# A change to a kernel

A Trainium2 kernel in raw Bass. Each change is traced through the code before it is run; then its result is given, and at the end why.

## The inputs

From the reference program:

~~~python
D_MODEL = 1024
BATCH = 1
SEQ = 256
DEPTH = 2
DEC_BATCH = 8
DEC_SEQ = 8
PAST_LEN = 1024
PAGE_SIZE = 128
H_A = 6
H_B = 6
H_C = 4
N_HEADS_TOT = H_A + H_B + H_C
D_HEAD = D_MODEL // N_HEADS_TOT
D_MIX = N_HEADS_TOT * D_HEAD
D_C = D_HEAD // 2
H_IDX = 8
D_IDX = D_HEAD
TOPK_MAX = 256
DIL_CFG = ((128, 1), (512, 4), (2048, 16))
A_WIN = 2048
N_BUCKETS = 32
MAX_DIST = 128
D_FF = 4 * D_MODEL
Q_BLOCK = 128
DN_ALPHA = (2 * DEPTH) ** 0.25
DN_BETA = (8 * DEPTH) ** -0.25
LN_EPS = 1e-5
PROJ_SIZES = (H_A * D_HEAD, H_A * D_HEAD, H_A * D_HEAD,
              H_B * D_HEAD, H_B * D_HEAD, H_B * D_HEAD,
              H_IDX * D_IDX, D_IDX, H_IDX,
              H_C * 2 * D_C, H_C * 2 * D_C, H_C * 2 * D_C)
N_IN = sum(PROJ_SIZES)
kernel_name = 'hybrid_dilated_dsa_diff_decoder'
~~~

The reference program's inputs, by name, type and shape:

~~~text
x_prompt: float32 [1, 256, 1024]
x_sample: float32 [8, 8, 1024]
cache_a_k: float32 [2, 8, 1024, 6, 64]
cache_a_v: float32 [2, 8, 1024, 6, 64]
cache_b_k: float32 [2, 80, 128, 6, 64]
cache_b_v: float32 [2, 80, 128, 6, 64]
cache_b_ik: float32 [2, 80, 128, 64]
cache_c_k: float32 [2, 80, 128, 4, 2, 32]
cache_c_v: float32 [2, 80, 128, 4, 64]
page_table: int32 [8, 8]
c_prompt: float32 [1, 1024]
c_sample: float32 [8, 1024]
rel_bias: float32 [32, 16]
w_ada_mix: float32 [2, 1024, 3072]
b_ada_mix: float32 [2, 3072]
w_in: float32 [2, 1024, 3656]
lam: float32 [2, 4, 32]
subln_g: float32 [2, 64]
w_o: float32 [2, 1024, 1024]
ln1_g: float32 [2, 1024]
ln1_b: float32 [2, 1024]
w_ada_mlp: float32 [2, 1024, 3072]
b_ada_mlp: float32 [2, 3072]
w_up: float32 [2, 1024, 4096]
w_down: float32 [2, 4096, 1024]
ln2_g: float32 [2, 1024]
ln2_b: float32 [2, 1024]
~~~

## The kernel

This version passes the check below. Parts that the changes do not touch are left out, as marked.

~~~python
import math
from contextlib import ExitStack
import numpy as np
import concourse.bass as bass
from concourse import mybir
F32 = mybir.dt.float32
BF16 = mybir.dt.bfloat16
I32 = mybir.dt.int32
ALU = mybir.AluOpType
ACT = mybir.ActivationFunctionType
AX_X = mybir.AxisListType.X
ds = bass.ds
P = 128
D = 1024
KD = D // P
DEPTH = 2
# ... lines 17 to 20 left out
T = TP + TS
# ... lines 22 to 42 left out
NZ = 22
VA, VB, VC = 0, 384, 768
KIWI = DH + HI
ADA_T, V_T, FEAT_T, WO_T, UP_T, DOWN_T = 24, 8, 20, 8, 32, 32
RING = 4
V_AT = ADA_T
FEAT_AT = V_AT + V_T
ADA2_AT = FEAT_AT + FEAT_T
WO_AT = ADA2_AT + ADA_T
UP_AT = WO_AT + WO_T
DOWN_AT = UP_AT + UP_T
TILES = DOWN_AT + DOWN_T
AT = {"mix": 0, "v": V_AT, "feat": FEAT_AT, "mlp": ADA2_AT, "wo": WO_AT, "up": UP_AT, "down": DOWN_AT}
def some(kind, l, first, last):
    return [(kind, l, i) for i in range(first, last)]
def weave(dense, ada):
    out, taken = [], 0
    for n, d in enumerate(dense):
        upto = len(ada) // 2 * (n + 1) // len(dense) * 2
        out += [d, *ada[taken:upto]]
        taken = upto
    return out
INDEXED = [QI + i for i in range(4)]
FEATS = [QA, QA + 1, QA + 2, KA, KA + 1, KA + 2, QC, KC]
LATE = [QC + 1, KC + 1, QB, QB + 1, QB + 2, KB, KB + 1, KB + 2]
MADE = INDEXED + [KI, WI] + FEATS + LATE
# ... lines 69 to 79 stand in the diff
START = [2, 1]
DOTS = [{6: 2, 7: 2, 8: 3, 9: 3, 10: 3, 11: 3}, {5: 2, 6: 2, 7: 2, 8: 2, 9: 2, 10: 3, 11: 3}]
def dots_behind(l, n):
    upto = [sum(c for m, c in DOTS[l].items() if m < x) for x in (n, n + 1)]
    return range(*upto)
FIRST = [t for q in (0, 2, 1, 3) for t in some("mix", 0, 4 * q, 4 * q + 4)]
INDEX = [[("feat", l, m) for m in INDEXED] for l in range(DEPTH)]
PROJ = [proj_tiles(l) for l in range(DEPTH)]
MID = [[("feat", l, m) for m in LATE] for l in range(DEPTH)]
HOMED = (3, 4, 5)
RINGED = [[t for i, t in enumerate(MID[l]) if i not in HOMED] for l in range(DEPTH)]
# ... lines 91 to 98 stand in the diff
G = 32
RC = 2 * G
A_W = NPG * HA * DH
ROW = 1024
K_AT, CK_AT, CV_AT, V_AT_ = 0, NPG * 384, NPG * 512, NPG * 640
SLOT = NPG * ROW
CHECKED = "every page number was checked where the indexer's keys of the first layer were loaded"
UNITS = 2 * NB
ITEMS = 16
PAGES = NPG * 16
PAIRS = NB // 2
HALF = PAST // 2
WIDTH = HALF + NT
P_ADA, P_LN, P_SUB, P_NLAM, P_COEF = 0, 48, 80, 81, 82
NPAR = 83
AT_O = [0, 1, 2, 4, 5, 6, 3, 7]
class Signal:
    def __init__(self, sem, per, depth=0, each=1):
        self.sem, self.per, self.each, self.spare = sem, per, each, depth * each
# ... lines 118 to 133 left out
def program(nc, a, out):
    ctx = ExitStack()
    with ctx:
        def sb(name, shape, dt=F32):
            return ctx.enter_context(nc.sbuf_tensor(name, shape, dt))
        def sem(name):
            return ctx.enter_context(nc.semaphore(name))
# ... lines 141 to 143 left out
        zT = sb("zT", [P, NZ, T])
# ... lines 145 to 148 left out
        ring = sb("ring", [P, RING, KD, P])
# ... lines 150 to 152 left out
        big = sb("big", [P, 2 * SLOT])
        kv = big[:, :].rearrange("p (s w) -> p s w", s=2)
# ... lines 155 to 157 left out
        uT = big[:, 0:FF // P * T].rearrange("p (m t) -> p m t", t=T)
        adarow = sb("adarow", [P, 512])
        PTi = adarow
        onehot = big[0:34, 0:NDIST]
        distb = big[0:H, 2048:2048 + NDIST]
        qs = sb("qs", [P, 2, P])
        qi = sb("qi", [P, PAIRS, 2, HI * NT])
        wall = sb("wall", [P, PAIRS, TS])
        rnew = sb("rnew", [P, PAIRS * NT])
        S = sb("S", [P, 2, L])
        znew = sb("znew", [P, 2 * (TS - NT) + NT])
        ptbuf = sb("ptbuf", [P, 9 * P])
        PT = ptbuf[:, :].rearrange("p (j r) -> p j r", j=9)
        osb = sb("osb", [P, P])
        workbuf = sb("workbuf", [P, 2 * WIDTH])
        work, scores = workbuf[:, 0:WIDTH], workbuf[:, WIDTH:2 * WIDTH]
        low, high = slice(0, TS), slice(TS, P)
        ahead = [x.rearrange("p (k m) -> p k m", k=KD)
                 for m in range(6) for x in (big[:, KD * P * (4 + m):KD * P * (5 + m)],
# ... lines 177 to 182 stand in the diff
        late_home = {i: x.rearrange("p (k m) -> p k m", k=KD) for i, x in zip(HOMED, (
            wkibuf[:, 0:KD * P], zT[:, QI:QI + 4, :].rearrange("p z t -> p (z t)")[:, 0:KD * P],
            oT[:, 4:8, :].rearrange("p k t -> p (k t)")[:, 0:KD * P]))}
        ik = [x[:, 0:PAST].rearrange("p (j w) -> p j w", j=NPG)
              for x in (*(big[:, FF // P * T + PAST * s:FF // P * T + PAST * s + PAST] for s in range(6)),
                        workbuf, ptbuf)]
        sel = sb("sel", [P, WIDTH], BF16)
        ranks = sb("ranks", [P, TOPK_S])
        bound = sb("bound", [P, 2])
        psc = sb("psc", [P, 384])
        psel = sb("psel", [P, 384], BF16)
        adaT = sb("adaT", [P, 2 * DEPTH, 24, NCOND])
        par_all = sb("par_all", [P, DEPTH, NPAR])
        gain = sb("gain", [P, KD, NCOND])
        shift = sb("shift", [P, KD, NCOND])
        sq = sb("sq", [P, 2, T])
        rstd = sb("rstd", [P, T])
        tmp = sq[:, 0, :]
# ... lines 201 to 223 left out
        mx = sb("mx", [P, 2, 4])
        nmx = sb("nmx", [P, 2, 4])
        sm = sb("sm", [P, 2, 4])
        rs = sb("rs", [P, 2, 4])
        mxi, nmxi, smi, rsi = (sb(f"{n}i", [P, 4]) for n in ("mx", "nmx", "sm", "rs"))
        psel_at = [TP, 0]
        dist_s = nc.dram_tensor("dist_sample", [H, REP, NDIST], F32, kind="Internal").ap()
        psf = ctx.enter_context(nc.psum_tensor("psf", [P, 8 * 512], F32))
        bank = [psf[:, 512 * i:512 * i + 512] for i in range(8)]
        passed = sem("passed")
        ld_cond = sem("ld_cond")
        ld_begin = sem("ld_begin")
        ld_first = sem("ld_first")
        ld_x = sem("ld_x")
        ld_const = sem("ld_const")
        ld_w = [sem(f"ld_w{s}") for s in range(RING)]
        ld_ahead = [sem(f"ld_ahead{m}") for m in range(6)]
# ... lines 241 to 246 stand in the diff
        ld_v = [sem(f"ld_v{s}") for s in range(2)]
        ld_ck = [sem(f"ld_ck{s}") for s in range(2)]
        ld_cv = [sem(f"ld_cv{s}") for s in range(2)]
        ld_dist = sem("ld_dist")
        st_dist = sem("st_dist")
        st_a = sem("st_a")
        st_state = sem("st_state")
        st_y = sem("st_y")
        zeroed = sem("zeroed")
        dist_ps = sem("dist_ps")
        dist_sb = sem("dist_sb")
        sig_exp = sem("sig_exp")
        silu_done = sem("silu_done")
        lam_sum = sem("lam_sum")
        lam_exp = sem("lam_exp")
        tile_used = sem("tile_used")
        ada_row = sem("ada_row")
        ada_tp = sem("ada_tp")
        ada_set = sem("ada_set")
# ... lines 266 to 339 left out
        def used(t):
            return PLACE[t] + 1
# ... lines 342 to 351 left out
        def gn_bank(c):
            return bank[(4, 2)[c]]
        def v_bank(g, tt):
            return (0, 1, 5, 6)[2 * g + tt]
        def up_bank(m):
            return bank[(5, 6, 0, 1)[m] if m < 4 else 6 + m % 2]
        def wo_bank(m):
            return bank[(5, 6, 0, 1)[m % 4]]
        def less_bank(k):
            return bank[k]
        def mean_bank(j):
            return bank[(2, 0)[j]]
        def square_bank(j):
            return bank[(7, 1)[j]]
        def ada_group(t):
            kind, l, i = t
            q = i // 4
            if kind == "mix" and l == 0 and q in (1, 2):
# ... lines 370 to 377 stand in the diff
        @block.sync
# ... lines 379 to 389 stand in the diff
                kind, l, i = FIRST[RING + m]
                sp.dma_start(ahead[m].rearrange("p k m -> p (k m)"), a["tiles"][l * TILES + AT[kind] + i]
                             ).then_inc(ld_ahead[m // 2], 16)
            def copy_cache(l, n):
                b, p0 = n // 4, 32 * (n % 4)
                sp.dma_start(out["cache_a"][l * NB + b, p0:p0 + 32, :],
                             a["cache_a"][l * NB + b, p0:p0 + 32, :]).then_inc(st_a, 16)
            def pages(b, why=None):
                sp.sem_inc(passed, 1)
                _, at = nc.values_load_multi_w_load_instructions(ptab[0:1, ds(b * NPG, NPG)], [mybir.EngineType.SP],
                                                                 min_val=0, max_val=N_PHYS - 1,
                                                                 skip_runtime_bounds_check_because=why)
                return at
            def load_pages(l, at, pool, w0, dst, signal, which=range(NPG)):
                for j in which:
                    sp.dma_start(dst[:, j, :], pool[ds(at[j] + l * N_PHYS, 1), :, w0:w0 + dst.shape[2]]
                                 .rearrange("o p w -> (o p) w")).then_inc(signal, 16)
            def load_ik(l, b):
# ... lines 408 to 420 left out
            def load_bias(n):
# ... lines 422 to 426 left out
                elif n < HA + HB + 2 * HC:
# ... lines 428 to 438 left out
            for t in FIRST[:RING]:
# ... lines 440 to 447 left out
            for l in range(DEPTH):
# ... lines 449 to 456 left out
                for n, t in enumerate(PROJ[l]):
# ... lines 458 to 464 left out
                    if t[0] == "mix" or t[0] == "mlp":
# ... lines 466 to 483 left out
                for t in RINGED[l][:RING - 1]:
                    load(t)
                def load_late(i):
                    sp.dma_start(late_home[i].rearrange("p k m -> p (k m)"),
                                 a["tiles"][l * TILES + AT["feat"] + LATE[i]]).then_inc(ld_late[i], 16)
# ... lines 489 to 503 left out
                load_keys(UNIT[2], at)
                for u in UNIT[:-2]:
                    then, after = UNIT[u.n + 2], UNIT[u.n + 3] if u.n + 3 < UNITS else None
                    at, was = pages(after.b, CHECKED) if after else None, at
                    if after:
                        sp.wait_ge(u_s.sem, u_s.done(l, u.n + 1))
                        load_keys(after, at)
                    if u.n + RING - 1 < len(RINGED[l]):
                        load(RINGED[l][u.n + RING - 1])
                    sp.wait_ge(u_o.sem, u_o.done(l, u.n))
                    if then.second:
                        load_b(l, then, was, 1)
                    else:
                        load_a(l, then, 1, 0, 1)
                    load_c(l, then, was, 1, range(NPG // 2 if then.second else NPG))
                for t in MIXOUT[l][:RING]:
                    load(t)
                sp.wait_ge(u_o.sem, u_o.done(l, UNITS - 1))
# ... lines 522 to 529 stand in the diff
                    if t[0] == "up" or t[0] == "down":
                        if d == 8:
                            sp.wait_ge(up_ps.sem, up_ps.done(l, 3))
                        if l + 1 < DEPTH and 8 <= d < 56 and d % 6 == 2:
                            load_ik(l + 1, d // 6 - 1)
                        if d % 2 == 1:
                            copy_cache(l, d // 2 - 2)
                        if d == 28:
                            sp.wait_ge(v_set.sem, v_set.done(l, 7))
                            sp.dma_start(out["vs"][l], vs[0:TS, :]).then_inc(st_state, 16)
                        if d == 30:
                            sp.dma_start(out["vp"][l], vp[:]).then_inc(st_state, 16)
# ... lines 542 to 547 stand in the diff
                            m = d // 2 - 24
                            sp.dma_start(index[m].rearrange("p k m -> p (k m)"),
                                         a["tiles"][(l + 1) * TILES + FEAT_AT + INDEXED[m]]).then_inc(ld_index[m], 16)
                        d += 1
                for t in GAP2[l]:
                    load(t)
                for n in range(4 * NB - 2, 4 * NB):
                    copy_cache(l, n)
            for k in range(1, KD, 2):
                if k < 6:
                    sp.wait_ge(ln_x.sem, ln_x.done(DEPTH - 1, KD + k))
                else:
                    sp.wait_ge(ln_y, 2)
                sp.dma_start(out["y"][:, k - 1:k + 1, :], xT[:, k - 1:k + 1, :]).then_inc(st_y, 16)
            sp.wait_ge(st_y, KD // 2 * 16)
            sp.wait_ge(st_a, DEPTH * 4 * NB * 16)
            sp.wait_ge(st_state, 48 * DEPTH)
        @block.gpsimd
        def _(pool):
# ... lines 567 to 589 left out
            for l in range(DEPTH):
# ... lines 591 to 596 left out
                for half in range(2):
                    q = slice(64 * half, 64 * half + 64)
                    for s in range(2):
                        tokens = zT[q, QI:QI + 4, TP:T].rearrange("p c (i s t) -> p s i c t", s=2, t=NT)
# ... lines 601 to 604 left out
                for u in UNIT:
# ... lines 606 to 608 left out
                    for half in range(2):
                        q = slice(64 * half, 64 * half + 64)
                        first = qs[q, u.s, NT * half:NT * half + NT]
                        pool.tensor_copy(bass.AP(first.tensor, first.offset, [list(first.ap[0]), [G, 3], [1, NT]]),
                                         zT[q, u.q:u.q + 3, t0:t0 + NT])
                        pool.drain()
                    for g in range(4):
                        q = slice(32 * g, 32 * g + 32)
                        pool.tensor_copy(qs[q, u.s, 3 * G + NT * g:3 * G + NT * g + NT], zT[q, u.qc, t0:t0 + NT])
# ... lines 618 to 623 left out
        def _(act):
# ... lines 625 to 632 left out
            def ada_out(t):
                n = ada_group(t)
                act.wait_ge(tile_used, used(t))
                if n:
                    act.wait_ge(ada_tp, n)
                act.activation(adarow[:], bank[3], ACT.Copy).then_inc(ada_row, 1)
            for g in range(4):
                ada_out(FIRST[4 * g + 3])
# ... lines 641 to 663 left out
            for l in range(DEPTH):
                if l:
                    act.wait_ge(st_state, 48 * l)
                def feature(m, ps):
                    if l and m in INDEXED:
                        act.wait_ge(index_ps, 4 * l - 4 + INDEXED.index(m) + 1)
                    elif m in LATE and LATE.index(m) in HOMED:
                        act.wait_ge(late_ps.sem, late_ps.done(l, HOMED.index(LATE.index(m))))
                    else:
                        act.wait_ge(tile_used, used(("feat", l, m)))
                    act.activation(zT[:, m, :], ps[:, 0:T], ACT.Copy, scale=zscale[:, m:m + 1]).then_inc(z_set.sem, 1)
# ... lines 675 to 677 left out
                for e in range(2):
                    ins = act.activation(zT[DH * e:DH * e + DH, KI, :], bank[0][0:DH, 0:T], ACT.Copy)
                ins.then_inc(z_set.sem, 1)
                act.activation(zT[0:HI, WI, :], bank[0][DH:KIWI, 0:T], ACT.Copy, scale=float(HI) ** -0.5
# ... lines 682 to 712 left out
                for t in PROJ[l]:
                    kind, _, i = t
                    if kind == "mix" or kind == "mlp":
                        if i % 4 == 3:
                            ada_out(t)
                        continue
                    if kind == "feat":
# ... lines 720 to 723 left out
                    if kind == "v" and i == V_T - 2:
                        exp_unit(UNIT[0])
                    if kind == "v" and i % 4 == 3:
                        g = i // 4
                        act.wait_ge(tile_used, used(t))
# ... lines 729 to 791 left out
                def squares(j, k):
                    act.wait_ge(res_set.sem, res_set.done(l, KD * j + k))
                    act.wait_ge(ln_acc.sem, ln_acc.free(l, (KD - 1) * j + k) if k < KD - 1
                                else ln_acc.done(l, (KD - 1) * j + k - 2))
                    act.activation(sq[:, k % 2, :], xT[:, k, :], ACT.Square).then_inc(ln_sq.sem, 1)
                def norm(j):
                    act.wait_ge(ln_m.sem, ln_m.done(l, j))
                    act.activation(rstd[:], mean_bank(j)[:, 0:T], ACT.Square).then_inc(ln_msq.sem, 1)
                    if j == 1 and l + 1 == DEPTH:
                        act.activation(hT[:, 0, :], mean_bank(j)[:, 0:T], ACT.Copy, scale=-1.0).then_inc(ln_mean, 1)
                    act.wait_ge(ln_var.sem, ln_var.done(l, j))
                    act.activation(rstd[:], rstd[:], ACT.Sqrt, bias=epsc[:]).then_inc(ln_std.sem, 1)
                    if j == 0 and GAP[l]:
                        ada_out(GAP[l][3])
                    if j == 1 and GAP2[l]:
                        ada_out(GAP2[l][3])
                    if j == 0 or l + 1 < DEPTH:
                        for k in range(KD):
# ... lines 810 to 815 stand in the diff
                            act.wait_ge(h_sample.sem, h_sample.done(l + j, KD * (1 - j) + k))
                        else:
                            act.wait_ge(ln_n.sem, ln_n.done(l, KD * j + k))
                        g = P_LN + 2 * KD * j + k
                        act.activation(xT[:, k, :], xT[:, k, :], ACT.Identity, scale=par_all[:, l, g:g + 1],
                                       bias=par_all[:, l, g + KD:g + KD + 1]).then_inc(ln_x.sem, 1)
                for k in range(KD):
                    squares(0, k)
                norm(0)
                for t in MLP[l]:
                    kind, _, m = t
                    if kind == "up":
                        if m < 4:
                            act.wait_ge(up_ps.sem, up_ps.done(l, m))
                        else:
                            act.wait_ge(tile_used, used(t))
                        act.wait_ge(up_set.sem, up_set.free(l, m))
                        act.activation(sq[:, m % 2, :], up_bank(m)[:, 0:T], ACT.Relu).then_inc(up_relu.sem, 1)
                    elif kind == "down":
                        if m % 4 == 3:
                            squares(1, m // 4)
                    elif m % 4 == 3:
                        ada_out(t)
                norm(1)
        @block.tensor
        def _(pe):
            for signal in (u_s, u_tp, u_o, i_tp, i_o, sc_ps):
                pe.sem_inc(signal.sem, signal.spare)
            def slot_of(t):
                r = ring_at(t)
                pe.wait_ge(ld_w[r % RING], 16 * (r // RING) + 16)
                return r % RING
            def wide(tile, kk):
                return tile.rearrange("p (e b) m -> p e (b m)", e=2)[:, kk, :]
            def h_wait(l, j, k):
                pe.wait_ge(h_prompt.sem, h_prompt.done(l, KD * j + k))
                pe.wait_ge(h_sample.sem, h_sample.done(l, KD * j + k))
            def chunk(t, ps, rhs):
                s = slot_of(t)
                for k in range(KD):
                    ins = pe.matmul(ps[:, 0:T], ring[:, s, k, :], rhs[:, k, :], start=k == 0, stop=k == KD - 1)
                ins.then_inc(tile_used, 1)
            def ada_tile(t):
                n, i = ada_group(t), t[2] % 4
                if i == 0 and n:
                    pe.wait_ge(ada_row, n)
                if t in FIRST[RING:]:
# ... lines 863 to 868 stand in the diff
                    c = 2 * i + kk
                    g = c % 4
                    ins = pe.matmul(bank[3][G * g:G * g + G, :], cz[:, c, :], wide(tile, kk), start=c < 4, stop=c >= 4)
                ins.then_inc(tile_used, 1)
                return n if i == 3 else None
            def ada_turn(n):
                pe.wait_ge(ada_row, n + 1)
                if n:
                    pe.wait_ge(ada_set, n)
                for q in range(4):
                    ins = pe.transpose(bank[4][:, P * q:P * q + P], adarow[:, P * q:P * q + P], ident[:])
                ins.then_inc(ada_tp, 1)
            def sums(l, j):
                pe.wait_ge(ln_acc.sem, ln_acc.done(l, (KD - 1) * (j + 1) - 1))
                pe.matmul(mean_bank(j)[:, 0:T], onesd[:], acc[:, 0, :], start=True, stop=False)
                pe.matmul(square_bank(j)[:, 0:T], onesd[:], acc[:, 1, :], start=True, stop=False)
                pe.wait_ge(res_set.sem, res_set.done(l, KD * j + KD - 1))
                pe.matmul(mean_bank(j)[:, 0:T], onesd[:], xT[:, KD - 1, :], start=False, stop=True).then_inc(ln_m.sem, 1)
# ... lines 887 to 897 left out
            for n, t in enumerate(FIRST):
                ada_tile(t)
                if n == 4:
                    pe.wait_ge(ld_begin, N_BEGIN)
                    ada_turn(0)
                if n in (7, 11):
                    ada_turn(n // 4)
                if n == 7:
                    for m, q in enumerate(INDEX[0]):
                        part_of_queries(m, q, range(KD // 2))
                if n == 11:
                    pe.wait_ge(ld_first, N_FIRST)
                    for c, (u0, u1) in enumerate(DIST):
                        pe.matmul(dist_ps_at(c), relb[:], big[0:34, u0:u1], start=True, stop=True).then_inc(dist_ps, 1)
            ada_turn(3)
            pe.wait_ge(zeroed, 2)
            for l in range(DEPTH):
                if l == 0:
                    for m, q in enumerate(INDEX[l]):
                        part_of_queries(m, q, range(KD // 2, KD)).then_inc(tile_used, 1)
                else:
# ... lines 919 to 924 stand in the diff
                            if k == KD - 1:
                                ins.then_inc(index_ps, 1)
                pe.wait_ge(ld_wki, 16 * l + 16)
                for k in range(KD):
                    ins = pe.matmul(bank[0][0:KIWI, 0:T], wki[:, k, DH:DH + KIWI], hT[:, k, :], start=k == 0, stop=k == KD - 1)
                ins.then_inc(z_ps.sem, 1)
                def prompt_dots(n):
                    qt, h = n // HI, n % HI
                    w = P if qt == 0 else TP
                    q = slice(64 * (h % 2), 64 * (h % 2) + 64)
                    pe.wait_ge(pd_relu.sem, pd_relu.free(l, n))
                    pe.matmul(bank[5 + n % 2][:, 0:w], zT[q, QI + h // 2, P * qt:P * qt + P], zT[q, KI, 0:w],
                              start=True, stop=True).then_inc(pd_ps.sem, 1)
                def pair_dots(i):
                    for b in (2 * i, 2 * i + 1):
                        pe.wait_ge(ld_ik[b], PAGES * l + PAGES)
                    pe.wait_ge(sd_relu.sem, sd_relu.free(l, i))
                    for q in range(2):
# ... lines 943 to 956 left out
                def beside(n):
                    d = n - START[l]
                    if n == 0:
# ... lines 960 to 963 left out
                        for qt in range(2):
                            pe.transpose(bank[7][:, HI * qt:HI * qt + HI], zT[0:HI, WI, P * qt:P * qt + P],
                                         ident[0:HI, 0:HI])
                        pe.matmul(bank[7][:, 64:128], rep[:], zT[0:HI, WI, TP:T], start=True, stop=True
# ... lines 968 to 973 left out
                    if d == 0:
                        for i in range(PAIRS):
                            for s in range(2):
                                t0 = TP + NT * (2 * i + s)
                                pe.matmul(bank[7][64 * s:64 * s + 64, 128 + NT * i:128 + NT * i + NT], qi[:, i, s, :],
                                          zT[:, KI, t0:t0 + NT], start=True, stop=True)
# ... lines 980 to 997 left out
                def logits(u):
# ... lines 999 to 1005 left out
                    for q in range(3):
# ... lines 1007 to 1009 left out
                        for c in range(4):
# ... lines 1011 to 1013 left out
                            else:
                                rhs = zT[:, u.k + c if c < 3 else u.kc, t0:t0 + NT]
# ... lines 1016 to 1060 left out
                def item_logits(n):
# ... lines 1062 to 1065 left out
                    for m in range(maps):
# ... lines 1067 to 1076 left out
                        ins = pe.matmul(dst, zT[q, cq, P * qt:P * qt + P], zT[q, ck, 0:w], start=True, stop=not topk)
# ... lines 1078 to 1098 left out
                                            PTi[:, 2 * P * kt + P * e:2 * P * kt + P * e + P], start=kt == 0,
                                            stop=kt == w // P - 1)
                    ins.then_inc(i_o.sem, 1)
                def mix_out(m, *ks):
                    s = slot_of(MIXOUT[l][m])
                    for k in ks:
                        ins = pe.matmul(wo_bank(m)[:, 0:T], ring[:, s, k, :], oT[:, AT_O[k], :], start=k == 0, stop=k == KD - 1)
                    return ins
                def part_of_late(i, ks):
                    if i in HOMED:
                        pe.wait_ge(ld_late[i], 16 * l + 16)
                        tile = late_home[i]
                    else:
                        tile = ring[:, slot_of(MID[l][i])]
                    for k in ks:
                        ins = pe.matmul(late_bank(i)[:, 0:T], tile[:, k, :], hT[:, k, :], start=k == 0, stop=k == KD - 1)
                    return ins
# ... lines 1116 to 1122 stand in the diff
                        n = ada_tile(t)
                        turned = n if n is not None else turned
                        continue
                    if kind == "feat":
                        if made == 1:
                            pe.wait_ge(z_set.sem, z_set.done(l, MADE_AT[WI]))
                        elif made:
                            pe.wait_ge(z_set.sem, z_set.done(l, MADE_AT[FEATS[made - 2]]))
                        chunk(t, feat_bank(made), hT)
                    else:
                        g, s = i // 4, i % 4
                        if i == 0:
                            pe.wait_ge(z_set.sem, z_set.done(l, MADE_AT[FEATS[-1]]))
                            pe.wait_ge(sc_copied.sem, sc_copied.done(l, 0))
                        if i == 4:
                            pe.wait_ge(pd_relu.sem, pd_relu.done(l, 2 * HI - 1))
                            pe.wait_ge(v_set.sem, v_set.done(l, 3))
                        slot = slot_of(t)
# ... lines 1141 to 1150 left out
                        ins.then_inc(tile_used, 1)
                    beside(made)
                    made += 1
                    if turned is not None:
                        ada_turn(turned)
                        turned = None
                    if kind == "v" and i == V_T - 2:
                        logits(UNIT[0])
                chunk(MID[l][0], late_bank(0), hT)
                for u in UNIT[:-1]:
# ... lines 1161 to 1169 left out
                    if u.n + 1 < len(LATE):
# ... lines 1171 to 1174 left out
                        part_of_late(i, range(KD // 2, KD)).then_inc(late_ps.sem if i in HOMED else tile_used, 1)
# ... lines 1176 to 1188 left out
                item_outputs(ITEMS - 1)
                for m in range(2, 4):
                    mix_out(m, 0, 1, 2)
                head_sums(0)
                turn_out(u)
                pe.wait_ge(u_out.sem, u_out.done(l, UNITS - 1))
                pe.wait_ge(i_out.sem, i_out.done(l, ITEMS - 1))
                for m in range(2):
                    mix_out(m, 3, 4, 5)
                head_sums(1)
                for m in range(2, 4):
                    mix_out(m, 3, 4, 5)
                pe.wait_ge(gn_set.sem, gn_set.done(l, 1))
                for m in range(4):
                    mix_out(m, 6, 7).then_inc(tile_used, 1)
                for m in range(4, KD):
                    pe.wait_ge(res_set.sem, res_set.done(l, m - 4))
                    mix_out(m, *range(KD)).then_inc(tile_used, 1)
# ... lines 1207 to 1223 stand in the diff
                        pe.wait_ge(up_relu.sem, up_relu.free(l, i))
                        chunk(t, up_bank(i), hT)
                    elif kind == "down":
                        m, q = i // 4, i % 4
                        if i == 0:
                            pe.wait_ge(up_set.sem, up_set.done(l, FF // P - 1))
                        if q == 0 and m >= 2:
                            pe.wait_ge(res_set.sem, res_set.done(l, KD + m - 2))
                        s = slot_of(t)
                        for k in range(KD):
                            ins = pe.matmul(bank[6 + m % 2][:, 0:T], ring[:, s, k, :], uT[:, KD * q + k, :],
                                            start=q + k == 0, stop=q == 3 and k == KD - 1)
                        ins.then_inc(tile_used, 1)
                    else:
                        n = ada_tile(t)
                        turned = n if n is not None else turned
                        continue
                    if turned is not None:
                        ada_turn(turned)
                        turned = None
                if turned is not None:
                    ada_turn(turned)
# ... lines 1246 to 1253 stand in the diff
                pe.matmul(less_bank(k)[:, 0:T], ident[:], hT[:, 0, :], start=False, stop=True).then_inc(ln_less, 1)
        @block.vector
        def _(dve):
            for signal in (pd_acc, u_logit, u_out, i_logit, i_out, up_set, ln_acc):
                dve.sem_inc(signal.sem, signal.spare)
            dve.wait_ge(sig_exp, 1)
            dve.tensor_scalar(sgm[:], sgm[:], 1.0, None, ALU.add)
            dve.drain()
            dve.reciprocal(sgm[:], sgm[:])
            dve.drain()
            dve.wait_ge(zeroed, 1)
            dve.tensor_tensor(cz[:, :, 0:NCOND], cT[:], sgm[:], ALU.mult).then_inc(silu_done, 1)
            dve.wait_ge(ld_begin, N_BEGIN)
            def ada_add(t):
                kind, l, i = t
                j, q = (1 if kind == "mlp" else 0), i // 4
                dve.wait_ge(ada_tp, ada_group(t) + 1)
# ... lines 1271 to 1285 left out
            ada_add(FIRST[3])
            ada_add(FIRST[7])
# ... lines 1288 to 1295 left out
            ada_add(FIRST[11])
            for c, (u0, u1) in enumerate(DIST):
                dve.wait_ge(dist_ps, c + 1)
                dve.tensor_copy(distb[:, u0:u1], dist_ps_at(c)).then_inc(dist_sb, 1)
            ada_add(FIRST[15])
# ... lines 1301 to 1394 left out
            def take8(taken):
                eight = ranks[:, 8 * taken:8 * taken + 8]
# ... lines 1397 to 1427 left out
            for l in range(DEPTH):
# ... lines 1429 to 1445 left out
                    dve.scalar_tensor_tensor(psc[:, at:at + w], S[:, n % 4 // 2, 256 * (n % 2):256 * (n % 2) + w],
                                             wiq[:, qt, h:h + 1],
                                             cmask[:, TP - w:TP] if h == 0 else psc[:, at:at + w], ALU.mult, ALU.add
                                             ).then_inc(pd_acc.sem, 1)
                    dve.drain()
                blocks = [(psel_at[0], P), (psel_at[1], TP)]
                def prompt_take8():
                    for e, (at, w) in enumerate(blocks):
                        dve.max(m8[:, e, :], psc[:, at:at + w])
                    dve.drain()
                    for e, (at, w) in enumerate(blocks):
                        dve.match_replace(psc[:, at:at + w], m8[:, e, :], psc[:, at:at + w], TAKEN)
                    dve.drain()
                def read_logits(u):
                    dve.wait_ge(u_s.sem, u_s.done(l, u.n))
                    dve.wait_ge(u_tp.sem, u_tp.free(l, u.n))
                    dve.sem_inc(passed, 1)
                    dve.tensor_tensor_reduce(out=S[:, 0, :], in0=psf[:, 0:L], in1=sbias[u.second][:], scale=1.0,
# ... lines 1464 to 1470 stand in the diff
                        turned = t if i % 4 == 3 else turned
                        continue
                    if made == START[l] + PAIRS:
                        dve.wait_ge(sc_sum.sem, sc_sum.done(l, 0))
                        dve.memset(work[low, HALF:WIDTH], TAKEN)
                        dve.tensor_copy(work[:, 0:HALF], bank[2])
                        dve.tensor_tensor(work[high, HALF:WIDTH], bank[7][0:TS, 256:256 + NT], smask[:], ALU.add
                                          ).then_inc(sc_copied.sem, 1)
                        dve.drain()
                        dve.tensor_copy(scores, work)
                    for k in dots_behind(l, made):
                        weigh(k)
                    if turned is not None:
                        ada_add(turned)
                        turned = None
                    if kind == "v" and i == V_T - 2:
                        if l == 0:
                            dve.wait_ge(ld_dist, N_DIST)
                        read_logits(UNIT[0])
                    while taken < (made - START[l] - PAIRS) * 2:
                        take8(taken)
                        taken += 1
                    made += 1
# ... lines 1494 to 1566 left out
                early = taken
                for u in UNIT[:-1]:
# ... lines 1569 to 1591 left out
                    while taken < upto:
                        take8(taken)
                        taken += 1
# ... lines 1595 to 1607 left out
                item_out(ITEMS - 1)
                place_outputs(UNIT[-1])
                dve.drain()
                head_squares(1)
                gains(l, 0)
                head_norm(0)
                head_norm(1)
                if l:
                    dve.wait_ge(ln_x.sem, ln_x.done(l - 1, 2 * KD - 1))
                for m in range(KD):
                    dve.wait_ge(tile_used, used(MIXOUT[l][m]))
                    residual(l, 0, m)
                norm(l, 0)
                if GAP[l]:
                    ada_add(GAP[l][3])
                turned = None
                for t in MLP[l]:
                    kind, _, i = t
# ... lines 1626 to 1631 stand in the diff
                        if i == 4 * KD - 1 and l + 1 < DEPTH:
                            gains(l, 1)
                        if i % 4 == 3:
                            dve.wait_ge(tile_used, used(t))
                            residual(l, 1, i // 4)
                    else:
                        turned = t if i % 4 == 3 else turned
                        continue
                    if turned is not None:
                        ada_add(turned)
                        turned = None
                if turned is not None:
                    ada_add(turned)
                norm(l, 1)
                if GAP2[l]:
                    ada_add(GAP2[l][3])
def bucket(dist):
    exact, n_buckets, far = 16, 32, 128
    n = max(dist, 0)
    if n < exact:
        return n
    return min(exact + int(math.log(n / exact) / math.log(far / exact) * (n_buckets - exact)), n_buckets - 1)
# ... lines 1654 to 1691 left out
def kernel(**inputs):
# ... lines 1693 to 1701 left out
    at = dict(zip(names, np.cumsum((0,) + sizes[:-1])))
    tiles, wki = [], []
    for l in range(DEPTH):
        part = {n: v["w_in"][l][:, at[n]:at[n] + s] for n, s in zip(names, sizes)}
        tiles += [wide(v["w_ada_mix"][l]),
# ... lines 1707 to 1711 left out
    def turned(k):
# ... lines 1713 to 1715 left out
    ca = np.stack([turned(v["cache_a_k"].reshape(-1, P, 384)), v["cache_a_v"].reshape(-1, P, 384)])
# ... lines 1717 to 1724 left out
    arrays = {
        "x": xs.reshape(T, KD, P).transpose(2, 1, 0), "cond": cond.reshape(NCOND, KD, P).transpose(2, 1, 0),
        "rel_bias": v["rel_bias"], "lam": v["lam"].reshape(1, -1), "page_table": v["page_table"].reshape(1, -1),
        "params": params, "tiles": np.concatenate(tiles), "wki": np.stack(wki),
        "cache_a": ca.reshape(2, DEPTH * NB, NPG, P, -1).transpose(1, 3, 0, 2, 4).reshape(DEPTH * NB, P, -1),
        "pool_bk": turned(v["cache_b_k"].reshape(n_pool, P, 384)), "pool_bv": v["cache_b_v"].reshape(n_pool, P, 384),
        "pool_ck": turned(v["cache_c_k"].reshape(n_pool, P, 256)), "pool_cv": v["cache_c_v"].reshape(n_pool, P, 256),
# ... lines 1732 to 1738 left out
    for name, x in arrays.items():
        x = np.ascontiguousarray(x)
        feeds[f"in_{name}"] = x
        ins[name] = nc.dram_tensor(f"in_{name}", x.shape, mybir.dt.from_np(x.dtype), kind="ExternalInput").ap()
    outs = {n: nc.dram_tensor(f"out_{n}", s, F32, kind="ExternalOutput").ap() for n, s in shapes.items()}
# ... lines 1744 to 1764 left out
~~~

## The check

Each version is built for the chip and then run in the instruction-level simulator with its race detector on. The run must end, and the outputs must be finite and agree with the reference within bounds. A version can fail by a data race, a semaphore race, a deadlock, NaN or inf, wrong values, a read of memory that it has not written, or a refusal by the build. The simulator fills memory that was never written with NaN and refuses most reads of bytes that still belong to an earlier tile.

## Change 1, to the kernel above

~~~diff
--- before.py
+++ after.py
@@ -69,11 +69,13 @@
 MADE_AT = {m: n for n, m in enumerate(MADE)}
 BESIDE = [(some("mix", 0, 16, ADA_T) if l == 0 else []) + some("mlp", l, 0, 16) for l in range(DEPTH)]
 GAP = [some("mlp", l, 16, 20) for l in range(DEPTH)]
-GAP2 = [some("mix", l + 1, 20, ADA_T) if l + 1 < DEPTH else [] for l in range(DEPTH)]
+GAP2 = [some("mix", l + 1, 16, 20) if l + 1 < DEPTH else [] for l in range(DEPTH)]
+MORE = [some("mlp", l, 20, ADA_T) for l in range(DEPTH)]
+MORE2 = [some("mix", l + 1, 20, ADA_T) if l + 1 < DEPTH else [] for l in range(DEPTH)]
 def mlp_tiles(l):
     dense = some("up", l, 0, UP_T) + some("down", l, 0, DOWN_T)
-    mix = some("mix", l + 1, 0, 20) if l + 1 < DEPTH else []
-    return dense[:4] + weave(dense[4:8], some("mlp", l, 20, ADA_T)) + weave(dense[8:60], mix) + dense[60:]
+    mix = some("mix", l + 1, 0, 16) if l + 1 < DEPTH else []
+    return dense[:8] + weave(dense[8:60], mix) + dense[60:]
 def proj_tiles(l):
     dense = [("feat", l, m) for m in FEATS] + some("v", l, 0, V_T)
     return dense[:1] + weave(dense[1:13], BESIDE[l]) + dense[13:]
@@ -91,8 +93,11 @@
 MIXOUT = [some("wo", l, 0, WO_T) for l in range(DEPTH)]
 MLP = [mlp_tiles(l) for l in range(DEPTH)]
 STREAM = FIRST + [t for l in range(DEPTH) for t in (*(INDEX[l] if l == 0 else []), *PROJ[l], *RINGED[l], *MIXOUT[l], *GAP[l],
-                                                    *MLP[l][4:], *GAP2[l])]
+                                                    *MORE[l], *MLP[l][4:], *GAP2[l], *MORE2[l])]
 PLACE = {t: n for n, t in enumerate(STREAM)}
+HOUSED = {t: i for l in range(DEPTH) for m in (MORE[l], MORE2[l]) for i, t in enumerate(m)}
+RINGS = [t for n, t in enumerate(STREAM) if t not in HOUSED and not RING <= n < len(FIRST)]
+RING_AT = {t: n for n, t in enumerate(RINGS)}
 DIST0 = L - 1
 NDIST = DIST0 + P
 REP = 16
@@ -177,6 +182,8 @@
                                              zT[:, :, :].rearrange("p z t -> p (z t)")[:, KD * P * m:KD * P * (m + 1)])]
         spare = [big[:, FF // P * T + KD * P * m:FF // P * T + KD * P * (m + 1)].rearrange("p (k m) -> p k m", k=KD)
                  for m in range(4)]
+        more = [[x[:, KD * P * m:KD * P * (m + 1)].rearrange("p (k m) -> p k m", k=KD) for m in range(4)]
+                for x in (big[:, 6 * KD * P:], zT[:, :, :].rearrange("p z t -> p (z t)"))]
         index = [x.rearrange("p (k m) -> p k m", k=KD)
                  for whole in (oT[:, :, :].rearrange("p k t -> p (k t)"), vp[:, :, :].rearrange("p e d -> p (e d)"))
                  for x in (whole[:, 0:KD * P], whole[:, KD * P:2 * KD * P])]
@@ -241,6 +248,7 @@
         ld_up = [sem(f"ld_up{m}") for m in range(4)]
         ld_index = [sem(f"ld_index{m}") for m in range(4)]
         ld_wki = sem("ld_wki")
+        ld_more = [sem(f"ld_more{j}") for j in range(2)]
         ld_late = {i: sem(f"ld_late{i}") for i in HOMED}
         ld_ik = [sem(f"ld_ik{b}") for b in range(NB)]
         ld_k = [sem(f"ld_k{s}") for s in range(2)]
@@ -370,8 +378,7 @@
                 q = 3 - q
             return 12 * l + (6 if kind == "mlp" else 0) + q
         def ring_at(t):
-            n = PLACE[t]
-            return n if n < RING else n - len(FIRST) + RING
+            return RING_AT[t]
         def loaded(l, u):
             i = u.n // 2
             return (128 + 4 * PAGES) * l + (128 + PAGES * (i - 3) if u.second else 32 * (i + 1))
@@ -379,11 +386,9 @@
         def _(sp):
             def load(t):
                 kind, l, i = t
-                n, r = PLACE[t], ring_at(t)
-                if RING <= r < 2 * RING:
-                    sp.wait_ge(tile_used, r - RING + 1)
-                elif r >= RING:
-                    sp.wait_ge(tile_used, n - RING + 1)
+                r = ring_at(t)
+                if r >= RING:
+                    sp.wait_ge(tile_used, used(RINGS[r - RING]))
                 sp.dma_start(ring[:, r % RING].rearrange("p k m -> p (k m)"),
                              a["tiles"][l * TILES + AT[kind] + i]).then_inc(ld_w[r % RING], 16)
             def load_ahead(m):
@@ -522,8 +527,14 @@
                 for m in range(4):
                     sp.dma_start(spare[m].rearrange("p k m -> p (k m)"), a["tiles"][l * TILES + UP_AT + m]
                                  ).then_inc(ld_up[m], 16)
+                def load_more(t, j):
+                    kind, at, i = t
+                    sp.dma_start(more[j][HOUSED[t]].rearrange("p k m -> p (k m)"), a["tiles"][at * TILES + AT[kind] + i]
+                                 ).then_inc(ld_more[j], 16)
                 for t in MIXOUT[l][RING:] + GAP[l]:
                     load(t)
+                for t in MORE[l]:
+                    load_more(t, 0)
                 d = 4
                 for t in MLP[l][4:]:
                     load(t)
@@ -542,6 +553,8 @@
                         if d == 34:
                             sp.wait_ge(z_set.sem, z_set.done(l, NZ - 1))
                             sp.dma_start(out["z"][l], zT[:, KA:KI + 1, :]).then_inc(st_state, 16)
+                        if MORE2[l] and d in (53, 55, 56, 57):
+                            load_more(MORE2[l][max(0, d - 54)], 1)
                         if l + 1 < DEPTH and d in (48, 50, 52, 54):
                             if d == 52:
                                 sp.wait_ge(st_state, 48 * l + 48)
@@ -810,6 +823,7 @@
                             act.wait_ge(ln_n.sem, ln_n.done(l, KD * j + k))
                             act.activation(hT[:, k, 0:TP], xT[:, k, 0:TP], ACT.Identity, scale=gain[:, k, 0:1],
                                            bias=shift[:, k, 0:1]).then_inc(h_prompt.sem, 1)
+                        ada_out((MORE, MORE2)[j][l][3])
                     for k in range(KD if j == 0 or l + 1 < DEPTH else 6):
                         if j == 0 or l + 1 < DEPTH:
                             act.wait_ge(h_prompt.sem, h_prompt.done(l + j, KD * (1 - j) + k))
@@ -863,6 +877,10 @@
                     m = PLACE[t] - RING
                     pe.wait_ge(ld_ahead[m // 2], 32)
                     tile = ahead[m]
+                elif t in HOUSED:
+                    j = 0 if t[0] == "mlp" else 1
+                    pe.wait_ge(ld_more[j], 64 * t[1] + 64 if j == 0 else 64 * t[1])
+                    tile = more[j][HOUSED[t]]
                 else:
                     tile = ring[:, slot_of(t)]
                 for kk in range(2):
@@ -919,6 +937,8 @@
                     for m in range(4):
                         pe.wait_ge(ld_index[m], 16 * l)
                     for k in range(KD):
+                        if k == 2:
+                            ada_turn(n)
                         h_wait(l, 0, k)
                         for m in range(4):
                             ins = pe.matmul(in_bank(m)[:, 0:T], index[m][:, k, :], hT[:, k, :], start=k == 0, stop=k == KD - 1)
@@ -1116,7 +1136,7 @@
                 def head_sums(c):
                     pe.wait_ge(gn_sq.sem, gn_sq.done(l, c))
                     pe.matmul(gn_bank(c)[:, 0:T], oneshd[:], sq[:, c, :], start=True, stop=True).then_inc(gn_ps.sem, 1)
-                turned, made = None, 0
+                turned, made = turned if l else None, 0
                 for t in PROJ[l]:
                     kind, _, i = t
                     if kind == "mix" or kind == "mlp":
@@ -1207,17 +1227,18 @@
                 sums(l, 0)
                 for t in GAP[l]:
                     n = ada_tile(t)
-                if GAP[l]:
-                    ada_turn(n)
+                for t in MORE[l]:
+                    turned = ada_tile(t)
                 for m in range(4):
                     pe.wait_ge(ld_up[m], 16 * l + 16)
                 for k in range(KD):
+                    if k == 2:
+                        ada_turn(n)
                     h_wait(l, 1, k)
                     for m in range(4):
                         ins = pe.matmul(up_bank(m)[:, 0:T], spare[m][:, k, :], hT[:, k, :], start=k == 0, stop=k == KD - 1)
                         if k == KD - 1:
                             ins.then_inc(up_ps.sem, 1)
-                turned = None
                 for t in MLP[l][4:]:
                     kind, _, i = t
                     if kind == "up":
@@ -1246,8 +1267,8 @@
                 sums(l, 1)
                 for t in GAP2[l]:
                     n = ada_tile(t)
-                if GAP2[l]:
-                    ada_turn(n)
+                for t in MORE2[l]:
+                    turned = ada_tile(t)
             pe.wait_ge(ln_mean, 1)
             for k in range(2, KD):
                 pe.matmul(less_bank(k)[:, 0:T], ident[:], xT[:, k, :], start=True, stop=False)
@@ -1464,7 +1485,7 @@
                                              scalar=-3e38, op0=ALU.add, op1=ALU.max, accum_out=mx[:, u.s, 0:1])
                     dve.drain()
                     dve.tensor_scalar(nmx[:, u.s, 0:1], mx[:, u.s, 0:1], -1.0, None, ALU.mult).then_inc(u_logit.sem, 1)
-                turned, made, taken = None, 0, 0
+                turned, made, taken = MORE2[l - 1][3] if l else None, 0, 0
                 for t in PROJ[l]:
                     kind, _, i = t
                     if kind == "mix" or kind == "mlp":
@@ -1626,6 +1647,8 @@
                     if kind == "up":
                         dve.wait_ge(up_relu.sem, up_relu.done(l, i))
                         dve.tensor_tensor(uT[:, i, :], sq[:, i % 2, :], sq[:, i % 2, :], ALU.mult).then_inc(up_set.sem, 1)
+                        if i == 4:
+                            turned = MORE[l][3]
                     elif kind == "down":
                         if i == 3:
                             dve.wait_ge(ln_x.sem, ln_x.done(l, KD - 1))
~~~

### Trace

1. Hunks in order.
- `GAP2` becomes mix 16..19. `MORE` (mlp 20..23) and `MORE2` (next mix 20..23) are new. `mlp_tiles` weaves only mix 0..15.
- `STREAM` gains MORE and MORE2. `HOUSED`, `RINGS` and `RING_AT` are new.
- `more[0]` is `big` from column 6144 and `more[1]` is `zT` flat 0..4095. Two semaphores `ld_more` are added.
- `ring_at` and `load` use RINGS. SP loads MORE after GAP, and MORE2 at d = 53, 55, 56, 57.
- ACT gets `ada_out((MORE, MORE2)[j][l][3])` after the prompt part of `hT`.
- PE: `ada_tile` reads `more`. The GAP turns move to `k == 2`. `turned` is carried into the MLP and PROJ loops.
- DVE: `turned` starts as `MORE2[l - 1][3]`, and at up 4 it becomes `MORE[l][3]`.

2. Group numbers from `12 * l + (6 if kind == "mlp" else 0) + q`. GAP[0] is 10, MORE[0] 11, woven mix 12..15, GAP2[0] 16, MORE2[0] 17, BESIDE[1] 18..21, GAP[1] 22, MORE[1] 23. PE, ACT and DVE must all meet them in this order. PE does: GAP, MORE, MLP, GAP2, MORE2, PROJ. ACT calls GAP, then MORE, then the MLP ones, GAP2, MORE2, PROJ. DVE adds GAP after norm, MORE at up 4, then the mix ones, GAP2, and MORE2 after the first feature. The orders agree.

3. `tile_used` against `PLACE`. PE increments once per MORE tile, between GAP and up 4. Up 0..3 increment `up_ps` only and are outside STREAM. STREAM has `*GAP[l], *MORE[l], *MLP[l][4:], *GAP2[l], *MORE2[l]`, the same order. In layer 1 the index chunks increment `index_ps` and INDEX is not in STREAM. The values of `used(t)` therefore match.

4. Ring. Entries 0..3 are FIRST[0..3]; FIRST[4..15] are excluded, so INDEX[0] gets r = 4..7 and waits for `used(RINGS[0..3])` = 1..4, the old values. Up 4 has as predecessor four ring entries back GAP[l][0], because MORE is skipped; its wait is that tile's `used`. Slots advance by one per ring load on both sides, so `16 * (r // RING) + 16` still counts the loads of a slot. PROJ[1][0] follows GAP2[0][3] and waits for GAP2[0][0]. Nothing waits for a later tile.

5. Can the layer-0 GAP/MORE chain deadlock? PE issues MORE[0]'s first tile after `ada_row >= 11`. ACT gives it in `ada_out(GAP[l][3])`, after the square root, which needs only `sums(l, 0)` and DVE's variance; that `ada_out` needs `ada_tp >= 10`, given during PROJ. PE then runs up k = 0 and 1, which need the normalised `hT` and the `ld_up` loads. `ada_turn(10)` needs `ada_row >= 11` and `ada_set >= 10`, both met. ACT finishes all eight `h_prompt`, then `ada_out` for group 11 waits `ada_tp >= 11`, which is that turn. PE's h waits at k = 2..7 are served by the ACT loop before this point and by Pool after DVE's norm. No cycle.

6. Group 11's turn. `turned = ada_tile(t)` ends with tile 23, where i = 3, so it is 11. The first MLP[4:] entry is up 4. After its chunk comes `ada_turn(11)`: `ada_row >= 12` from ACT, issued before any Relu, and `ada_set >= 11` from DVE's `ada_add(GAP)` before its up loop. DVE at i = 4 needs `up_relu` of 4 and then `ada_tp >= 12`; PE reaches that right after the chunk. The first woven mix tile needs `ada_row >= 12`, already met. The gate of chunks 20..23 is first needed at the mlp residuals, later on DVE.

7. Weave of 16 tiles over 52 dense ones: `8 * (n + 1) // 52 * 2`. The first pair comes at n = 6, the second at n = 12, the last pair after dense[59]. Group 15 is added after down 28 (dense 60), and `gains(l, 1)` is called at down 31. The gains see all of groups 12..15.

8. The join of layers. After layer 0, n = 16 and `turned` = 17. Does anything printed overwrite n before `ada_turn(n)` at k = 2? Between them stand the MORE2 loop, the index waits, and the h waits and matmuls of k = 0 and 1; no. `ada_turn(16)` waits `ada_row >= 17` from `ada_out(GAP2)` and `ada_set >= 16`. DVE's `ada_add(GAP2[0][3])` then gets `ada_tp >= 17`. ACT's MORE2 output waits the same value after all `h_prompt`, so index k = 0, 1 can run. After the first feature `ada_turn(17)` needs `ada_row >= 18` and `ada_set >= 17`. Group 18's first tile needs `ada_row >= 18`. PROJ keeps `dense[:1]` before any woven tile, so `turned` is not overwritten.

9. PSUM banks. The Trainium skill's PSUM page makes two engines in one bank and quadrant an error. MORE fills bank 3 while norm uses 2 and 7; up 0..3 use 5, 6, 0, 1; the turn uses 4. In layer 1, is bank 3 or 4 among `in_bank(m)` or the first feature's bank? Those definitions are left out. What is printed: mean and square take 0 and 1, ada takes 3 and 4, prompt dots 5 and 6. No printed line puts index or feature 0 in 3 or 4, so no conflict is shown. A transpose in bank 4 between matmuls clears bits of bank 4 only, so the open sums in other banks survive.

10. `more[0]`. T is 256 + 64 = 320, so `uT` is columns 0..10239 and `spare` starts at 10240. `more[0]` is 6144..10239, touching neither `spare` nor `ik`. It overlays both kv slots; SP has waited `u_o.done(l, UNITS - 1)` before it, and PE matmuls complete in program order, so earlier unit reads are over. It also overlays `uT` chunks 19..31. DVE writes chunk 19 after the Relu of up 19, whose PE chunk comes after the MORE matmuls. Ordered.

11. `more[1]`. `zT` has 22 * 320 = 7040 columns, so 4096 fit. The store of `zT[:, KA:KI + 1, :]` may overlap. The z, vs and vp stores each add 16, and `sp.wait_ge(st_state, 48 * l + 48)` stands at d = 52, before the first MORE2 load at d = 53. Whatever the positions of KA and QI, the store has landed. Attention reads of `zT` precede `u_o` and the later `tile_used` values that SP waited for. Pool's reads feed PE operands consumed before then.

12. Rewriting of `zT` in layer 1. ACT's first feature waits `index_ps`, incremented at k = 7, after PE's MORE2 matmuls in queue order. The late tile homed at QI comes after the indexer's use. No read-write overlap is left.

13. `ld_more` counts. Four loads of 16 make 64. MLP waits 64 then 128; mix has t[1] = 1 and waits 64. Each waits for the full sum, as the DMA page requires, so no partial count is trusted. Layer 1's loads are issued after SP has seen later `tile_used` values, so they cannot meet layer 0's wait.

14. Edges: MORE2[1] is empty, but the ACT call with j = 1 is under `if j == 0 or l + 1 < DEPTH`, so it is never indexed. SP guards with `if MORE2[l]`, PE loops over nothing. d = 53, 55, 56, 57 give items 0, 1, 2, 3. For l = 0 PE and DVE both start PROJ with None.

15. Weighing. No fault was found. The riskiest access is the load of MORE2 over `zT` that a store still reads; the `st_state` wait at d = 52 closes it. The remaining doubt is the unprinted `in_bank` and `feat_bank`. A pass is forecast.

Verdict before the run: it passes the check (chance of passing: 86 in 100).

### Result

The version failed with a data race.

~~~text
RaceCondition: Single-core race (core 0)
READ(adaT) without proper synchronization with prior op WRITE(adaT) which is DVE instruction #674, but this READ is only synchronized with DVE instructions through #673.
Prior Instruction I-15174 : DVE TensorScalarPtr out=[dt.float32@adaT_set+540:[[864, 128], [1, 36]]] in=[dt.float32@adaT_set+540:[[864, 128], [1, 36]], 1, dt.float32@par_all_set+95:[[166, 128], [1, 4], [0, 9]]] op0=AluOpType.add reverse0=False op1=AluOpType.add reverse1=False apply_transpose=False is_tensor_scalar_addr=False is_scalar_tensor_tensor=True is_tensor_tensor_scan=False negate_second_output=False  update:S[ada_set]++1
Current Instruction I-15175 : DVE TensorTensor out=[dt.float32@gain_set:[[72, 128], [1, 72]]] in=[dt.float32@adaT_set+504:[[864, 128], [1, 72]], dt.float32@par_all_set+64:[[166, 128], [1, 8], [0, 9]]] op=AluOpType.mult 
~~~

## Trying a fix

Step 7 places group 15's add and `gains(l, 1)` but takes program order for visibility. The prior write starts at 540 = 2 * 216 + 12 * 9, which is layer 1's mix chunks 12..15, group 15. The current read starts at 504 and covers chunks 8..15. The change to `weave(dense[8:60], mix)` with 16 tiles puts the last pair after down 27, so DVE calls `ada_add` after down 28. Downs 29 and 30 issue nothing on DVE, and down 31 calls `gains` next: I-15174, then I-15175. Nothing makes DVE instruction #674 complete first; its `ada_set` increment is awaited only in `ada_turn(16)`, later. Before, mix 16..19 ended the weave. The repair must order write before read. A drain at the only close reader keeps the new weave. The printed gate readers follow their adds at a distance, with drains in between.

~~~diff
--- before.py
+++ after.py
@@ -1654,4 +1654,5 @@
                             dve.wait_ge(ln_x.sem, ln_x.done(l, KD - 1))
                         if i == 4 * KD - 1 and l + 1 < DEPTH:
+                            dve.drain()
                             gains(l, 1)
                         if i % 4 == 3:
~~~

The drain makes DVE finish group 15's add before `gains` reads `adaT`, the idiom the kernel uses between dependent DVE instructions. It changes no semaphore count and no space, and it waits for DVE alone, so it cannot close a cycle. The run stopped near the end of layer 0; the layer join, the load over `zT` and the left-out banks were possibly not yet checked. Those are the remaining risk, and a pass is likelier. Chance of passing: 80 in 100.

The patched version passed the check.

The run confirms that an order between group 15's add and `gains(l, 1)` was missing, and on no chip was it run. The patch cures the fault and keeps the new weave; the added drain is issued once, in layer 0. "The printed gate readers follow their adds at a distance" is partly a guess, because the body of `residual` is left out. No other printed place needs mending.

## Why change 1 failed

The rule comes from the message, and the Trainium skill's VectorE page agrees: program order on VectorE does not make a read-after-write safe. Before the change group 15 was added after down 18, and group 16's add after down 28 waited for `ada_tp >= 17`. That count comes from `ada_turn(16)`, which waits for `ada_set >= 16`, so group 15's add was complete before `gains`. The change moved that turn and that add behind the call. That page measures stale reads on trn2 for close pairs; here the reader takes 36 other columns first, so what a chip returns is not settled.

The trace in hindsight. Step 7 failed. It placed the add and the call correctly, then concluded "The gains see all of groups 12..15", without listing what DVE issues between the two. The `dve.wait_ge(tile_used, used(t))` of down 31 stands after the call, so it could not help. The body of `gains` is not printed, but the step's own claim that it uses groups 12..15 was enough to raise the question.

Step 15's "No fault was found" falls with it. Step 9 closed on the absence of a printed bank conflict, which proves nothing by itself, though the patched version passed with those banks unchanged. Of the deciding steps, the orders and counts in 2, 3, 4 and 13 hold on recount.

To carry over. When a change moves a write, a read or a wait on VectorE, check each later read of the written bytes for a drain or a completion wait in between. The wait may run through another engine, as it did here before the change. Correct program order is not enough.
